# A change to a kernel

A Trainium2 kernel in raw Bass for eight cores. Each change is traced through the code before it is run; then its result is given, and at the end why.

## The inputs

From the reference program:

~~~python
D_MODEL = 1024
BATCH = 8
SEQ = 4096
DEPTH = 1
D_FF = 2816
D_A = D_MODEL
D_B = D_MODEL
GROUP = 128
CONV_A = 31
CONV_B = 3
EPS = 1e-6
SPLITS = (D_A, 2 * D_A, 2 * D_A + D_B, 2 * D_A + 2 * D_B, 2 * D_A + 3 * D_B, 2 * D_A + 3 * D_B + D_MODEL)
D_IN = 2 * D_A + 3 * D_B + 2 * D_MODEL
kernel_name = "macaron_gated_conformer_shortconv_hybrid"
def setup_inputs(seed: int = 0) -> dict:
    key = jax.random.key(seed)
    ks = jax.random.split(key, 24)
    f32 = jnp.float32
    def nrm(k, shape, fan_in):
        return jax.random.normal(k, shape, f32) * (fan_in ** -0.5)
    def gain(k, shape):
        return 1.0 + 0.01 * jax.random.normal(k, shape, f32)
    L = DEPTH
    return {
        "x": jax.random.normal(ks[0], (BATCH, SEQ, D_MODEL), f32),
        "ffn1_norm": gain(ks[1], (L, D_MODEL)),
        "ffn1_w_gate": nrm(ks[2], (L, D_MODEL, D_FF), D_MODEL),
        "ffn1_w_up": nrm(ks[3], (L, D_MODEL, D_FF), D_MODEL),
        "ffn1_w_down": nrm(ks[4], (L, D_FF, D_MODEL), D_FF),
        "mix_norm": gain(ks[5], (L, D_MODEL)),
        "w_in": nrm(ks[6], (L, D_MODEL, D_IN), D_MODEL),
        "a_dw_w": nrm(ks[7], (L, CONV_A, D_A), CONV_A),
        "a_dw_b": 0.01 * jax.random.normal(ks[8], (L, D_A), f32),
        "a_ln_g": gain(ks[9], (L, D_A)),
        "a_ln_b": 0.01 * jax.random.normal(ks[10], (L, D_A), f32),
        "a_w_out": nrm(ks[11], (L, D_A, D_MODEL), D_A),
        "b_conv_w": nrm(ks[12], (L, CONV_B, D_B), CONV_B),
        "b_w_out": nrm(ks[13], (L, D_B, D_MODEL), D_B),
        "w_o": nrm(ks[14], (L, D_MODEL, D_MODEL), D_MODEL),
        "ffn2_norm": gain(ks[15], (L, D_MODEL)),
        "ffn2_w_gate": nrm(ks[16], (L, D_MODEL, D_FF), D_MODEL),
        "ffn2_w_up": nrm(ks[17], (L, D_MODEL, D_FF), D_MODEL),
        "ffn2_w_down": nrm(ks[18], (L, D_FF, D_MODEL), D_FF),
        "final_norm": gain(ks[19], (D_MODEL,)),
    }
~~~

## The kernel

This version passes the check below. Parts that the changes do not touch are left out, as marked.

~~~python
import numpy as np
import concourse.bass as bass
import concourse.mybir as mybir
from contextlib import ExitStack
from concourse.bass_utils import run_bass_kernel_spmd
F32 = mybir.dt.float32
BF16 = mybir.dt.bfloat16
ALU = mybir.AluOpType
AF = mybir.ActivationFunctionType
N_CORES = 8
D = 1024
KC = 8
SEQ = 4096
W = 1024
NB = W // 512
NT = SEQ // W
FF = 2816
FC = FF // 128
DN = 11
CA = 31
CB = 3
HA = CA - 1
HB = CB - 1
EPS = 1e-6
V_FFN1, V_MIX, V_FFN2, V_FINAL = 0, 8, 16, 24
V_ADWB, V_ALNG, V_ALNB, V_ADW = 32, 40, 48, 56
V_BCW = V_ADW + 8 * CA
NV = V_BCW + 8 * CB
RING = 6 // NB
NSLOT = 6
NFP = 5
NSTG = 8
NSQ = 2
NABUF = 2
# ... lines 35 to 40 stand in the diff
RESIDENT = [u for u in UNITS if u[:2] in ((0, 1), (NT - 1, 2))]
HALVED = [u[0] for n, ph in enumerate(PHASES) for u in ph[:1] if u[:2] == (n - 1, 2)]
def span(a):
    if isinstance(a, tuple) and len(a) == 3:
        return a[2] * 512, a[2] * 512 + 512
    return 0, W
def tile(a):
    return a[0] if isinstance(a, tuple) else a
def merged_key(t, e):
    return (t, 0, e) if t in HALVED else t
def parts(t, which):
    return [u for u in UNITS if u[:2] == (t, which)]
# ... lines 53 to 60 left out
    kind, i = pid_key
    if kind in ("gu1", "dn1"):
# ... lines 63 to 84 left out
    for (kind, i), n in PID.items():
        out[n] = np.concatenate(seqs[kind][16 * i:16 * i + 16], axis=1)
    return out
def pack_vecs(inp):
    v = np.zeros((128, NV), np.float32)
    def col(a):
        return np.asarray(a, np.float32).reshape(8, 128).T
# ... lines 92 to 101 left out
    v[:, V_BCW:V_BCW + 8 * CB] = bcw.reshape(CB, 8, 128).transpose(2, 1, 0).reshape(128, 8 * CB)
    return v
MM = 216.0 * NB
SLACK = 400.0
COST_PE = {"f": 16 * MM, "d": 22 * MM, "head": 16 * MM, "tail": 24 * MM, "g": 16 * MM, "m": 16 * MM, "o": 8 * MM,
# ... lines 107 to 113 stand in the diff
    pe = [0.0]
    dve = [0.0]
    taps = []
# ... lines 117 to 122 stand in the diff
    def put(kind, a, b=0):
        order.append((kind, a, b))
# ... lines 125 to 135 stand in the diff
            tap()
    def head():
        if heads and len(taps) <= 12:
            t, j = heads[0]
            if ready["um"] >= t and (t == 0 or ready["ln"] >= 8 * (t - 1) + j):
                heads.pop(0)
                fill(pe[0] + COST_PE["head"])
                put("head", t, j)
                taps.extend((t, j, k) for k in range(1, CA))
    def flush():
        while late and late[0][0] <= 0:
            put(*late.pop(0)[1])
    def main(kind, a, b):
        fill(pe[0] + cost(COST_PE, kind, a))
        put(kind, a, b)
        for x in late:
            x[0] -= 1
        flush()
        head()
        pe[0] = max(pe[0], dve[0] - (RING - 1) * 8 * MM)
    def unit(u, nxt, same, um_for, fin_for, merged):
# ... lines 157 to 163 stand in the diff
                late.append([2, ("os", merged, f + 1)])
                if f == 6:
# ... lines 166 to 171 stand in the diff
                if f == 5:
                    ready["um"] = 0
# ... lines 174 to 188 stand in the diff
                put("um", um_for, d - 1)
        if u == LAST:
            for x in late:
                x[0] = 0
            flush()
# ... lines 194 to 214 stand in the diff
                norm["l2"] = True
            elif norm["la"] == KC:
                put("lp", t, 0)
                put("lp", t, 1)
# ... lines 219 to 244 stand in the diff
        if t not in HALVED:
            for i in range(2):
                put("u", nxt, i)
            main("m", t, KC - 1)
# ... lines 249 to 254 left out
        else:
            main("m", t, KC - 1)
            for e in (0, 1):
                a = merged_key(t, e)
                for i in range(KC):
                    main("o", a, i)
                    late.append([2, ("os", a, i)])
                    if i == KC - 1:
                        late.append([2, ("ro", a, 0)])
# ... lines 264 to 274 stand in the diff
        if p == 0:
            heads.extend((0, j) for j in range(KC))
        for n, u in enumerate(ph):
            same = n + 1 < len(ph)
            nxt = UNITS[UNITS.index(u) + 1] if u != LAST else None
            um_for = p + 1 if not same and p + 1 < NT else None
            unit(u, nxt, same, um_for, fin_for, merged)
            merged = None
            fin_for = u if u[1] == 2 else None
        if p < NT:
            while heads and heads[0][0] == p:
                while len(taps) > 12:
                    tap()
                head()
            if p + 1 < NT:
                heads.extend((p + 1, j) for j in range(KC))
# ... lines 291 to 298 stand in the diff
        U_BUF[_u] = (_p + 1) % 2
class Tables:
    def __init__(self, sem):
        self.num = {}
# ... lines 303 to 306 left out
        num = self.num
        self.group = {}
        self.freed = []
        self.fp = {}
        self.fp_freed = []
        self.sq = {}
        self.stg = {}
        self.stg_list = []
        self.stg_prev = []
        entry, counts, owner = 0, [0] * NSTG, [None] * NSTG
        self.store = {}
# ... lines 318 to 320 left out
        for s in ORDER:
# ... lines 322 to 333 left out
            if fps:
                self.fp[s] = len(self.fp_freed)
                self.fp_freed += [(sem[k], v) for k, v in fps]
            if kind in ("xs", "ds", "os"):
                self.sq[s] = len(self.sq)
            if kind in ("rx", "rd", "ro"):
                self.root[s] = len(self.root) + 1
            if kind in ("xs", "ds", "os") and b == 0 or kind == "lp" and b == 0:
                self.stat[s] = len(self.stat_freed)
                if kind == "lp":
# ... lines 344 to 351 stand in the diff
                if entry % NSTG + wide > NSTG:
                    entry += 1
                e = entry % NSTG
                entry += wide
                counts[e] += 16
                self.stg[s] = (e, wide, counts[e])
                self.stg_list.append(s)
# ... lines 359 to 366 stand in the diff
        at = {}
        self.pos = {}
        for i, s in enumerate(ORDER):
            self.pos[s] = i
        for s in ORDER:
# ... lines 372 to 378 stand in the diff
                keys, own = [("tl", c) for c in range(24 * b // 16, (24 * b + 23) // 16 + 1)], (kind, a)
            elif kind in ("g", "m"):
                keys, own = [("gg" if kind == "g" else "yy", b)], (kind, a)
            elif kind == "o":
                keys, own = [("oo", b // 2)], (kind, a)
# ... lines 384 to 414 left out
        for key, n in self.slab.items():
            first.setdefault(n, self.pos[key[0]])
        for n in self.wb:
            self.back_at.setdefault(first[n], []).append(n)
# ... lines 419 to 427 stand in the diff
            return [("d", u, b) for u in parts(tile(a), 1)]
        if kind in ("u", "d") and a[1] == 2:
            return [("o", merged_key(a[0], e), b) for e in (a[2:] if a[0] in HALVED else (0,))]
        if kind == "fin":
# ... lines 432 to 438 stand in the diff
    nc = bass.Bass("TRN2", target_bir_lowering=False)
    xT = nc.dram_tensor("xT", [NT, KC, 128, W], F32, kind="ExternalInput").ap()
    wpack = nc.dram_tensor("wpack", [NSLAB, 128, SLABW], F32, kind="ExternalInput").ap()
    vecs_d = nc.dram_tensor("vecs", [128, NV], F32, kind="ExternalInput").ap()
    outT = nc.dram_tensor("outT", [NT, KC, 128, W], F32, kind="ExternalOutput").ap()
    wbf = nc.dram_tensor("wbf", [NSLAB, 128, SLABW], BF16).ap()
    hs = nc.dram_tensor("hs", [NT, KC, 128, W], F32).ap()
    with ExitStack() as st:
        def sb(name, shape, dt):
            return st.enter_context(nc.sbuf_tensor(name, shape, dt))
        ub = [sb("ub%d" % i, [128, KC, W], BF16) for i in range(2)]
        reg = sb("reg", [128, 24, W], BF16)
        acc = sb("acc", [128, KC, W], F32)
        abuf = [sb("abuf%d" % i, [128, HA + W], F32) for i in range(NABUF)]
        cxb = [sb("cx%d" % i, [128, HB + W], F32) for i in range(NCX)]
# ... lines 454 to 456 left out
        sq = [sb("sq%d" % i, [128, W], BF16) for i in range(NSQ)]
        fp = [sb("fp%d" % i, [128, W], F32) for i in range(NFP)]
        rsX = sb("rsX", [128, W], F32)
# ... lines 460 to 465 left out
        statp = [st.enter_context(nc.psum_tensor("pst%d" % i, [128, W], F32)) for i in range(2 // NB)]
        S = {k: st.enter_context(nc.semaphore("s_" + k)) for k in SEMS}
        s_load = [st.enter_context(nc.semaphore("s_load%d" % i)) for i in range(NSLOT)]
        s_cast = [st.enter_context(nc.semaphore("s_cast%d" % i)) for i in range(NSLOT)]
        s_stage = [st.enter_context(nc.semaphore("s_stage%d" % i)) for i in range(NSTG)]
        s_store = [st.enter_context(nc.semaphore("s_store%d" % i)) for i in range(NST)]
        s_out = st.enter_context(nc.semaphore("s_final"))
        s_back = [st.enter_context(nc.semaphore("s_back%d" % i)) for i in range(NWB)]
        s_x0 = [st.enter_context(nc.semaphore("s_x%d" % i)) for i in range(KC)]
        T = Tables(S)
        num = T.num
        H = W // 2
        act = [reg[:, f, :] for f in range(FC)]
        bact = [reg[:, j, :] for j in range(8)]
        aact = [reg[:, 8 + j, :] for j in range(8)]
        mm = [reg[:, 16 + j, :] for j in range(8)]
# ... lines 482 to 491 left out
        def staged(s):
            e, _, count = T.stg[s]
            return s_stage[e], count
        def chunk(s):
            e, wide, _ = T.stg[s]
            return stage[:, e * 512:(e + wide) * 512]
        def wblk(n, c):
# ... lines 499 to 509 stand in the diff
        def rs_for(s):
            kind, a, _ = s
            lo, hi = span(a)
            if kind == "um":
                return rsM[a % 2][:]
            if kind == "fin":
                return rs2[:, lo:hi]
            return (rsX if a[1] == 1 else rs2)[:, lo:hi]
        def root_for(s):
            kind, a, _ = s
            if kind == "um":
# ... lines 521 to 531 stand in the diff
        def roots_before(s):
            found = []
            for half in range(*span(s[1]), 512):
                prev = [o for o in ORDER[:T.pos[s]] if o[0] in ("rx", "rd", "ro") and span(o[1])[0] <= half < span(o[1])[1]
# ... lines 536 to 543 left out
        def tensor_program(pe):
            def block(out, lhs, rhs, first, last, a=None):
                lo, hi = span(a)
# ... lines 547 to 553 left out
            def warm(n):
                for _ in range(n):
                    pe.matmul(ring[RING - 1][:, 0:512], lhsT=ones[:], rhs=act[0][:, 0:512], start=True, stop=True)
            pe.wait_ge(S["ones"], 1)
            pe.wait_ge(S["zero"], 1)
            warm(8)
            for s in ORDER:
# ... lines 561 to 572 stand in the diff
                    else:
                        r = eight(ps(g), n, 0, u, a)
                    r.then_inc(S["gate"], 1)
                    if g + 1 >= RING:
                        pe.wait_ge(*T.freed[g + 1 - RING])
                    eight(ps(g + 1), n, 8, u, a).then_inc(S["up"], 1)
                elif kind == "d":
                    g = T.group[s]
                    pe.wait_ge(*T.freed[g - RING])
                    for f in range(FC):
# ... lines 583 to 588 left out
                        r = block(ps(g), wblk(n, c), act[f], f == 0, f == FC - 1, a)
                    r.then_inc(S["down"], 1)
                elif kind in ("xs", "ds", "os"):
                    if s in T.stat and T.stat[s]:
# ... lines 593 to 599 stand in the diff
                    u = [ub[a % 2][:, k, :] for k in range(KC)]
                    g = T.group[s]
                    pe.wait_ge(*landed(n))
                    if b == 0:
                        pe.wait_ge(S["um"], num["um", a, 7])
                    pe.wait_ge(*T.freed[g - RING])
                    eight(ps(g), n, 8, u).then_inc(S["ag"], 1)
                    pe.wait_ge(*T.freed[g + 1 - RING])
                    eight(ps(g + 1), n, 0, u).then_inc(S["av"], 1)
                elif kind == "tail":
                    u = [ub[a % 2][:, k, :] for k in range(KC)]
                    g = T.group[s]
                    for part, name in enumerate(("bxp", "bcp", "bb")):
                        pe.wait_ge(*T.freed[g + part - RING])
# ... lines 614 to 620 left out
                elif kind == "lp":
                    s0 = ("lp", a, 0)
                    g = T.group[s0]
                    if b == 0:
                        pe.wait_ge(*T.freed[g - RING])
                        pe.wait_ge(*T.stat_freed[T.stat[s] - 1])
                    for j in range(4 * b, 4 * b + 4):
                        pe.wait_ge(S["la"], 2 * num["la", a, j])
# ... lines 629 to 631 left out
                elif kind == "g":
# ... lines 633 to 636 left out
                    pe.wait_ge(*T.freed[g - RING])
                    eight(ps(g), n, 0, u).then_inc(S["ga"], 1)
                    pe.wait_ge(*T.freed[g + 1 - RING])
                    eight(ps(g + 1), n, 8, u).then_inc(S["gb"], 1)
                elif kind == "m":
# ... lines 642 to 644 left out
                    if b == 0:
                        pe.wait_ge(S["aact"], num["ln", a, 7])
                        pe.wait_ge(S["bact"], num["tail", a, 7])
                    pe.wait_ge(*T.freed[g - RING])
                    eight(ps(g), n, 0, aact).then_inc(S["ya"], 1)
                    pe.wait_ge(*T.freed[g + 1 - RING])
                    eight(ps(g + 1), n, 8, bact).then_inc(S["yb"], 1)
                elif kind == "o":
                    n = T.slab[s, ("oo", b // 2)]
                    g = T.group[s]
                    pe.wait_ge(*landed(n))
                    pe.wait_ge(*T.freed[g - RING])
                    for k in range(KC):
                        if b == 0 and (k == 0 or k > 5):
# ... lines 659 to 668 stand in the diff
                if kind in ("xs", "ds", "os"):
# ... lines 670 to 678 stand in the diff
                    elif kind == "ds":
                        d = ("d", a, b)
                        ac.wait_ge(S["h"], num[d])
                        src = acc[:, b, lo:hi] if a in RESIDENT else chunk(d)
                    else:
                        o = ("o", a, b)
                        ac.wait_ge(S["h2"], num[o])
                        src = acc[:, b, lo:hi] if tile(a) == NT - 1 else chunk(o)
# ... lines 687 to 692 stand in the diff
                    for p in roots_before(s):
                        ac.wait_ge(*scaled(p))
                    ac.wait_ge(S["stat"], T.sq[x, a, 7] + 1)
                    ac.activation(out=rs_of(s), in_=statp[0][:, lo:hi], func=AF.Sqrt, bias=EPS, scale=1.0).then_inc(S["root"], 1)
                elif kind == "f":
                    i = T.fp[s]
                    lo, hi = span(a)
                    if i >= NFP:
                        ac.wait_ge(*T.fp_freed[i - NFP])
                    ac.wait_ge(S["gate"], n)
                    ac.activation(out=fp[i % NFP][:, lo:hi], in_=ps(T.group[s])[:, lo:hi], func=AF.Silu).then_inc(S["silu"], 1)
                elif kind == "head":
                    i = T.fp[s]
                    buf = abuf[(n - 1) % NABUF]
                    ac.wait_ge(*T.fp_freed[i - NFP])
                    ac.wait_ge(S["ag"], n)
                    ac.activation(out=fp[i % NFP][:], in_=ps(T.group[s])[:], func=AF.Tanh, scale=0.5).then_inc(S["th"], 1)
                    if n > NABUF:
                        ac.wait_ge(S["tap"], HA * (n - NABUF))
# ... lines 712 to 716 left out
                    ac.activation(out=buf[:, 0:HA], in_=ahist[:, b, :], func=AF.Copy).then_inc(S["hin"], 1)
                    ac.wait_ge(S["glu"], n)
                    ac.wait_ge(S["hin"], n)
                    ac.activation(out=ahist[:, b, :], in_=buf[:, W:W + HA], func=AF.Copy).then_inc(S["hout"], 1)
                    if a == 0:
                        ac.wait_ge(S["half"], 1)
                        ac.wait_ge(S["um"], num["um", 0, 7])
                        ac.wait_ge(*stored(("d", (0, 1), b)))
                    else:
                        ac.wait_ge(S["aact"], num["ln", a - 1, b])
                    ac.activation(out=acc[:, b, :], in_=buf[:, 0:W], func=AF.Identity, scale=col(V_ADW + b * CA),
                                  bias=col(V_ADWB + b)).then_inc(S["tap0"], 1)
                elif kind == "tail":
                    i = T.fp[s]
                    buf = cxb[(n - 1) % NCX]
                    ac.wait_ge(*T.fp_freed[i - NFP])
                    ac.wait_ge(S["bxp"], n)
                    ac.activation(out=fp[i % NFP][:], in_=ps(T.group[s])[:], func=AF.Copy).then_inc(S["bx"], 1)
                    if n > NCX:
                        ac.wait_ge(S["bact"], n - NCX)
                    if a == 0:
                        ac.wait_ge(S["hist"], 2)
                    else:
                        ac.wait_ge(S["cout"], n - KC)
                    ac.activation(out=buf[:, 0:HB], in_=bhist[:, b, :], func=AF.Copy).then_inc(S["cin"], 1)
# ... lines 742 to 747 stand in the diff
                    ac.wait_ge(S["tap"], HA * num["head", a, b])
                    ac.activation(out=aact[b], in_=acc[:, b, :], func=AF.Square).then_inc(S["la"], 1)
                    ac.activation(out=mm[b], in_=acc[:, b, :], func=AF.Copy).then_inc(S["la"], 1)
                elif kind == "l1":
                    ac.wait_ge(S["lp"], 2 * n)
# ... lines 753 to 759 stand in the diff
                elif kind == "g":
                    i = T.fp[s]
                    ac.wait_ge(*T.fp_freed[i - NFP])
                    ac.wait_ge(S["ga"], n)
                    ac.activation(out=fp[i % NFP][:], in_=ps(T.group[s])[:], func=AF.Tanh, scale=0.5).then_inc(S["tha"], 1)
                    ac.wait_ge(*T.fp_freed[i + 1 - NFP])
                    ac.wait_ge(S["gb"], n)
                    ac.activation(out=fp[(i + 1) % NFP][:], in_=ps(T.group[s] + 1)[:], func=AF.Tanh, scale=0.5).then_inc(S["thb"], 1)
        def last_unit(t):
            return PHASES[t][-1]
        def vector_program(ve):
# ... lines 771 to 777 left out
            for s in ORDER:
                kind, a, b = s
                n = num[s]
                if kind == "f":
                    lo, hi = span(a)
# ... lines 783 to 788 left out
                    ve.tensor_tensor(out=act[b][:, lo:hi], in0=fp[T.fp[s] % NFP][:, lo:hi], in1=ps(T.group[s] + 1)[:, lo:hi],
                                     op=ALU.mult).then_inc(S["act"], 1)
                elif kind == "d":
                    lo, hi = span(a)
                    x = acc[:, b, lo:hi] if a in RESIDENT else chunk(s)
# ... lines 794 to 800 stand in the diff
                elif kind in ("rx", "rd", "ro"):
                    ve.wait_ge(S["root"], T.root[s])
                    ve.reciprocal(out=rs_of(s), in_=rs_of(s)).then_inc(S["rstd"], 1)
                elif kind in ("u", "um", "fin"):
                    ve.wait_ge(S["rstd"], T.root[root_for(s)])
                    if kind == "fin":
                        lo, hi = span(a)
                        if a not in RESIDENT:
                            ve.wait_ge(*staged(s))
                        src = acc[:, b, lo:hi] if a in RESIDENT else chunk(s)
                        out, gain = src, V_FINAL
                    elif kind == "um":
                        if b == 0 and a >= 2:
                            ve.wait_ge(S["gb"], num["g", a - 2, 7])
                        if b == 0:
                            ve.wait_ge(S["up"], num["f", um_after(a), FC - 1])
                        if a > 0:
                            ve.wait_ge(*staged(s))
                        out, gain = ub[a % 2][:, b, :], V_MIX
# ... lines 820 to 832 stand in the diff
                        else:
                            ve.wait_ge(*staged(s))
                            src = chunk(s)
                    ve.scalar_tensor_tensor(out=out, in0=src, scalar=col(gain + b), in1=rs_for(s), op0=ALU.mult,
                                            op1=ALU.mult).then_inc(S[kind], 1)
                elif kind == "head":
                    i = T.fp[s]
                    buf = abuf[(n - 1) % NABUF]
# ... lines 841 to 847 left out
                elif kind == "tap":
                    j, k = b
                    h = num["head", a, j]
                    buf = abuf[(h - 1) % NABUF]
                    if k == 1:
                        ve.wait_ge(S["tap0"], h)
                    else:
                        ve.wait_ge(S["tap"], n - 1)
                    ve.scalar_tensor_tensor(out=acc[:, j, :], in0=buf[:, k:k + W], scalar=col(V_ADW + j * CA + k),
                                            in1=acc[:, j, :], op0=ALU.mult, op1=ALU.add).then_inc(S["tap"], 1)
# ... lines 858 to 881 stand in the diff
                    ve.wait_ge(S["mean"], n)
                    ve.tensor_tensor(out=lnr, in0=nmr, in1=nmr, op=ALU.mult).then_inc(S["msq"], 1)
                    ve.wait_ge(S["msq"], n)
                    ve.tensor_tensor(out=lnr, in0=ps(T.group["lp", a, 0])[:], in1=lnr, op=ALU.subtract).then_inc(S["var"], 1)
# ... lines 886 to 892 left out
                elif kind == "ln":
                    ve.wait_ge(S["la"], 2 * num["la", a, b])
                    ve.tensor_tensor(out=acc[:, b, :], in0=acc[:, b, :], in1=lnr, op=ALU.mult).then_inc(S["lmul"], 1)
                    ve.wait_ge(S["lmul"], n)
                    ve.wait_ge(S["nmr"], num["l2", a, 0])
                    ve.tensor_tensor(out=acc[:, b, :], in0=acc[:, b, :], in1=nmr, op=ALU.add).then_inc(S["ladd"], 1)
                elif kind == "m":
# ... lines 900 to 902 left out
                    ve.wait_ge(S["tha"], num["g", a, b])
                    ve.wait_ge(S["ya"], n)
                    ve.scalar_tensor_tensor(out=p[:], in0=p[:], scalar=1.0, in1=ps(g)[:], op0=ALU.add, op1=ALU.mult).then_inc(S["t1"], 1)
                    ve.wait_ge(S["thb"], num["g", a, b])
                    ve.wait_ge(S["yb"], n)
                    ve.scalar_tensor_tensor(out=q[:], in0=q[:], scalar=1.0, in1=ps(g + 1)[:], op0=ALU.add, op1=ALU.mult).then_inc(S["t2"], 1)
                    if b == 0:
                        ve.wait_ge(S["ladd"], num["ln", a, 7])
                    ve.wait_ge(S["t1"], n)
                    ve.wait_ge(S["t2"], n)
                    ve.tensor_tensor(out=mm[b], in0=p[:], in1=q[:], op=ALU.add).then_inc(S["mm"], 1)
                elif kind == "o":
                    ve.wait_ge(*staged(s))
                    ve.wait_ge(S["out"], n)
                    lo, hi = span(a)
                    out = acc[:, b, lo:hi] if tile(a) == NT - 1 else chunk(s)
                    if tile(a) == NT - 1:
                        ve.wait_ge(S["aact"], num["ln", tile(a), b])
# ... lines 921 to 926 stand in the diff
                t = p[0] - 1
                return (S["yb"], num["m", t, 7]) if f == 0 else (S["out"], num["o", merged_key(t, 1), 7])
            if i == 0 or f > 0 or UNITS[i - 1][:2] == u[:2]:
# ... lines 930 to 941 left out
        def gpsimd_program(po):
            for i, s in enumerate(ORDER):
                kind, a, b = s
                for n in T.load_at.get(i, []):
                    if T.casts[n]:
                        if n >= NSLOT:
# ... lines 948 to 975 stand in the diff
                    sp.wait_ge(*landed(n))
                    if w >= NWB:
                        sp.wait_ge(s_back[w % NWB], 16 * (w // NWB))
                    sp.dma_start(out=wbf[PID[T.slabs[n]]], in_=slots[n % NSLOT][:]).then_inc(s_back[w % NWB], 16)
                for n in T.load_at.get(i, []):
                    if not T.casts[n]:
                        key = T.slabs[n]
                        sp.wait_ge(*T.released[n - NSLOT][:2])
                        if n - NSLOT in T.wb:
                            sp.wait_ge(*written(T.slabs[n - NSLOT]))
                        sp.wait_ge(*written(key))
                        sp.dma_start(out=slots[n % NSLOT][:], in_=wbf[PID[key]]).then_inc(s_load[n % NSLOT], 16)
                for m in T.stage_at.get(i, []):
                    t = T.stg_list[m]
                    kind, a, b = t
                    for o in T.stg_prev[m]:
                        if o[0] == "xs":
                            sp.wait_ge(S["sq"], T.sq[o] + 1)
                        elif o[0] in ("u", "um"):
                            sp.wait_ge(S[o[0]], num[o])
                        elif o in T.store:
                            sp.wait_ge(*stored(o))
                            if o[0] == "d":
                                sp.wait_ge(S["sq"], T.sq["ds", o[1], o[2]] + 1)
                            elif o[0] == "o":
                                sp.wait_ge(S["sq"], T.sq["os", o[1], o[2]] + 1)
                        else:
                            sp.wait_ge(S["h2"], num[o])
                    for o in T.sources(t):
                        sp.wait_ge(*stored(o))
                    lo, hi = span(a)
# ... lines 1007 to 1011 left out
                if s[:2] == ("fin", LAST):
                    lo, hi = span(LAST)
# ... lines 1014 to 1040 left out
~~~

## The check

Each version is built for the chip and then run in the instruction-level simulator with its race detector on. The run must end, and the outputs must be finite and agree with the reference within bounds. A version can fail by a data race, a semaphore race, a deadlock, NaN or inf, wrong values, a read of memory that it has not written, or a refusal by the build. The simulator fills memory that was never written with NaN and refuses most reads of bytes that still belong to an earlier tile. The race detector takes semaphore waits and drains, with what follows from them, as order. Queue order serves between TensorE's matmuls and transposes, except in the row-tile case below; on another engine it does not order a compute instruction's write after an earlier compute instruction's read, whatever the distance. It also counts as data races, when nothing orders them, two engines on one PSUM bank and 32-partition quadrant, reads included; two matmuls from different row tiles of one tiling mode into one bank and quadrant; and two Pool instructions in which different Q7 cores both read or both write the same 16 partitions, the cores being counted from each operand's start partition. A wait on an engine's compute instruction covers its earlier compute instructions. Most reads of SBUF or PSUM bytes last written under another tensor's name are refused, padding included.

## Change 1, to the kernel above

~~~diff
--- before.py
+++ after.py
@@ -35,6 +35,8 @@
 NCX = 1
 NST = 8
 NWB = 6
+NHEAD = 4
+LANDS = 8000.0
 PHASES = [[(1, 1), (2, 1)], [(3, 1, 0), (0, 2)], [(3, 1, 1), (1, 2)], [(2, 2, 0), (2, 2, 1)], [(3, 2, 0), (3, 2, 1)]]
 UNITS = [(0, 1)] + [u for ph in PHASES for u in ph]
 LAST = UNITS[-1]
@@ -107,7 +109,7 @@
            "xs": MM, "ds": MM, "os": MM, "lp": 8 * MM}
 _TT = (W + 145) / 0.96
 _ST = (W + 207) / 0.96
-COST_DVE = {"f": _TT, "d": _TT, "u": _ST, "um": _ST, "fin": _ST, "head": _TT, "tail": 2 * _TT + 2 * _ST + (W / 2 + 150) / 0.96,
+COST_DVE = {"f": _TT, "d": _TT, "u": _ST, "um": _ST, "fin": _ST, "head": _TT, "tail": _TT, "tb": 2 * _ST + _TT,
             "l1": 3 * _TT, "l2": W * 6.4 + _TT, "ln": 2 * _TT, "m": 3 * _TT, "o": _TT, "rx": W * 6.4, "rd": W * 6.4, "ro": W * 6.4}
 def plan():
     order = []
@@ -117,6 +119,7 @@
     heads = []
     late = []
     ready = {"um": -1, "ln": -1}
+    clock = []
     def cost(table, kind, a):
         c = table.get(kind, 0.0)
         return c / 2 + (80.0 if table is COST_DVE else 0.0) if c and span(a) != (0, W) else c
@@ -125,11 +128,17 @@
         pe[0] += cost(COST_PE, kind, a)
         if kind in COST_DVE:
             at = pe[0] if kind in COST_PE else 0.0
+            if kind == "tail":
+                at -= 8 * MM
             dve[0] = max(dve[0], at) + cost(COST_DVE, kind, a)
+        if kind == "sw":
+            ready["ln"] = 8 * a + b
+        clock.append((pe[0], dve[0]))
     def tap():
         t, j, k = taps.pop(0)
         order.append(("tap", t, (j, k)))
         dve[0] += _ST
+        clock.append((pe[0], dve[0]))
     def fill(until):
         dve[0] = max(dve[0], pe[0])
         while taps and dve[0] + _ST <= until + SLACK:
@@ -157,7 +166,7 @@
         first_xs = 3 if merged is None else 11
         every = 2 if merged is None else 1
         other = nxt is not None and nxt[:2] == u[:2] and same
-        for f in range(FC):
+        for f in range(NHEAD if u == (0, 1) else 0, FC):
             main("f", u, f)
             if merged is not None and f < 7:
                 main("o", merged, f + 1)
@@ -166,6 +175,7 @@
                     late.append([2, ("ro", merged, 0)])
             if fin_for is not None and 1 <= f < 9:
                 put("fin", fin_for, f - 1)
+                late.append([2, ("fs", fin_for, f - 1)])
             if u == (1, 1) and 2 <= f < 6:
                 put("um", 0, 2 * f - 4)
                 put("um", 0, 2 * f - 3)
@@ -174,15 +184,17 @@
             if other and 6 <= f < 14:
                 put("u", nxt, f - 6)
             if nxt is not None and nxt[1] == 1 and nxt[2:] != (1,):
+                if u == (0, 1):
+                    first_xs, every = NHEAD + 1, 1
                 if first_xs <= f < first_xs + 8 * every and (f - first_xs) % every == 0:
                     put("xs", nxt[0], (f - first_xs) // every)
                 if f == 20:
                     put("rx", nxt[0])
         for d in range(KC):
             main("d", u, d)
-            late.append([1, ("ds", u, d)])
+            late.append([2, ("ds", u, d)])
             if d == KC - 1:
-                late.append([1, ("rd", u, 0)])
+                late.append([2, ("rd", u, 0)])
             if same and not other:
                 put("u", nxt, d)
             elif um_for is not None and d > 0:
@@ -194,21 +206,14 @@
             for k in range(KC):
                 put("fin", u, k)
     def mixer(t, nxt, um_for, fin_for):
-        fill(pe[0] + COST_PE["tail"])
-        put("tail", t, 0)
-        if um_for is not None:
-            put("um", um_for, KC - 1)
-            ready["um"] = um_for
-        for x in late:
-            x[0] = 0
-        flush()
+        whole = [0]
         norm = {"la": 0, "lp": False, "l2": False, "ln": 0}
         def norm_step(forced):
             if norm["l2"]:
-                for _ in range(3):
+                for _ in range(2):
                     if norm["ln"] < KC:
                         put("ln", t, norm["ln"])
-                        ready["ln"] = 8 * t + norm["ln"]
+                        late.append([1, ("sw", t, norm["ln"])])
                         norm["ln"] += 1
             elif norm["lp"]:
                 put("l2", t)
@@ -219,26 +224,38 @@
                 put("l1", t)
                 norm["lp"] = True
             else:
-                while forced and taps:
+                while forced and taps and taps[0][0] == t:
                     tap()
-                whole = taps[0][1] if taps else KC
                 for _ in range(4):
-                    if norm["la"] < whole:
+                    if norm["la"] < whole[0]:
                         put("la", t, norm["la"])
                         norm["la"] += 1
-        norm_step(False)
-        for j in range(1, KC):
-            main("tail", t, j)
+        for j in range(KC):
+            whole[0] = taps[0][1] if taps and taps[0][0] == t else KC
+            fill(pe[0] + COST_PE["tail"] - 8 * MM)
+            put("tail", t, j)
+            for x in late:
+                x[0] -= 1
+            if j == 0 and um_for is not None:
+                put("um", um_for, KC - 1)
+                ready["um"] = um_for
+            flush()
             norm_step(j >= 3)
+            if taps:
+                tap()
+            put("tb", t, j)
+            if j >= 3:
+                head()
+            pe[0] = max(pe[0], dve[0] - (RING - 1) * 8 * MM)
         main("g", t, 0)
         norm_step(True)
         for i in range(1, KC):
             main("g", t, i)
             norm_step(True)
             if fin_for is not None:
-                put("fin", fin_for, i - 1)
-                if i == KC - 1:
-                    put("fin", fin_for, i)
+                for k in range(i - 1, i + 1 if i == KC - 1 else i):
+                    put("fin", fin_for, k)
+                    late.append([2, ("fs", fin_for, k)])
             if i < KC - 1:
                 main("m", t, i - 1)
         main("m", t, KC - 2)
@@ -264,11 +281,14 @@
                     if e == 1 and i >= 4:
                         put("u", nxt, 2 * i - 8)
                         put("u", nxt, 2 * i - 7)
-    for k in range(KC):
-        put("xs", 0, k)
-    put("rx", 0)
-    for k in range(KC):
-        put("u", (0, 1), k)
+    for e in (0, 1):
+        for k in range(KC):
+            put("xs", (0, 0, e), k)
+        put("rx", (0, 0, e))
+        for k in range(KC):
+            put("u", (0, 1, e), k)
+        for f in range(NHEAD):
+            main("f", (0, 1, e), f)
     unit((0, 1), (1, 1), True, None, None, None)
     fin_for = merged = None
     for p, ph in enumerate(PHASES):
@@ -291,8 +311,8 @@
             mixer(p, PHASES[p + 1][0], p + 1 if p + 1 < NT else None, fin_for)
             fin_for = None
             merged = None if p in HALVED else p
-    return order
-ORDER = plan()
+    return order, clock
+ORDER, CLOCK = plan()
 U_BUF = {(0, 1): 1}
 for _p, _ph in enumerate(PHASES):
     for _u in _ph:
@@ -344,8 +364,8 @@
                     self.stat_freed.append((sem["mean"], n // 2 + 1))
                 else:
                     self.stat_freed.append((sem["root"], len(self.root) + 1))
-            staged = kind in ("xs", "um", "fin") or kind in ("u", "d") and a not in RESIDENT or kind == "o"
-            if kind in ("xs", "um") and a == 0 or kind == "fin" and a in RESIDENT:
+            staged = kind in ("xs", "um", "fin") or kind in ("u", "d") and a[:2] != (0, 1) and a not in RESIDENT or kind == "o"
+            if kind in ("xs", "um") and tile(a) == 0 or kind == "fin" and a in RESIDENT:
                 staged = False
             if staged:
                 wide = (span(a)[1] - span(a)[0]) // 512
@@ -359,8 +379,8 @@
                 self.stg_prev.append([o for n, o in enumerate(owner[e:e + wide]) if o is not None and (n == 0 or o != owner[e])])
                 for n in range(wide):
                     owner[e + n] = s
-            if kind == "d" and a[:2] != (NT - 1, 2) or kind == "fin" and a != LAST or kind == "o" and tile(a) != NT - 1:
-                self.store[s] = len(self.store)
+            if kind == "ds" and a[:2] != (NT - 1, 2) or kind == "fs" or kind == "os" and tile(a) != NT - 1:
+                self.store[{"ds": "d", "fs": "fin", "os": "o"}[kind], a, b] = len(self.store)
         self.slabs = []
         self.slab = {}
         self.released = []
@@ -372,7 +392,7 @@
             kind, a, b = s
             if kind in ("f", "d"):
                 keys = [("gu%d" % a[1], b)] if kind == "f" else [("dn%d" % a[1], c) for c in range(22 * b // 16, (22 * b + 21) // 16 + 1)]
-                own = (kind, a)
+                own = (kind, (0, 1) if a[:2] == (0, 1) else a)
             elif kind == "head":
                 keys, own = [("hd", b)], (kind, a)
             elif kind == "tail":
@@ -419,9 +439,16 @@
         self.stage_at = {}
         at = 0
         for m, s in enumerate(self.stg_list):
-            i = max([self.pos[o] + 1 for o in self.stg_prev[m]] + [self.pos[o] + 12 for o in self.sources(s)] + [0])
-            at = max(at, min(i, self.pos[s]))
+            free = max([self.after(o, 1000.0 if o[0] in ("xs", "u", "um") or o not in self.store else LANDS) for o in self.stg_prev[m]]
+                       + [self.after(o, LANDS) for o in self.sources(s)] + [0])
+            at = max(at, min(free, self.pos[s]))
             self.stage_at.setdefault(at, []).append(m)
+    def after(self, s, ns):
+        i = self.pos[s]
+        until = max(CLOCK[i]) + ns
+        while i < len(ORDER) - 1 and CLOCK[i][0] < until:
+            i += 1
+        return i
     def sources(self, s):
         kind, a, b = s
         if kind == "um" or kind == "o":
@@ -432,7 +459,7 @@
             return [("d", a, b)]
         return []
 SEMS = ["gate", "up", "silu", "act", "down", "h", "av", "ag", "th", "hin", "hout", "tap0", "glu", "tap", "bxp", "bcp", "bb",
-        "bx", "cin", "cout", "cx", "v", "bact", "ga", "gb", "tha", "thb", "ya", "yb", "t1", "t2", "mm", "out", "h2",
+        "bx", "cin", "cout", "cx", "v0", "v", "bact", "ga", "gb", "tha", "thb", "ya", "yb", "t1", "t2", "mm", "out", "h2",
         "sq", "stat", "root", "rstd", "u", "um", "fin", "la", "lp", "mean", "msq", "var", "lvar", "lroot", "lrs", "nmr", "lmul", "ladd", "aact",
         "ones", "zero", "hist", "vec", "half"]
 def build():
@@ -499,11 +526,13 @@
             return slots[n % NSLOT][:, (c % 16) * 128:(c % 16 + 1) * 128]
         def col(c):
             return vecs[:, c:c + 1]
+        def u_buf(a):
+            return 1 if a[:2] == (0, 1) else U_BUF[a]
         def rs_of(s):
             kind, a, _ = s
             lo, hi = span(a)
             if kind == "rx":
-                return rsX[:]
+                return rsX[:, lo:hi]
             if kind == "ro":
                 return rs2[:, lo:hi]
             return (rsM[a[0] % 2] if a[1] == 1 else rs2)[:, lo:hi]
@@ -521,11 +550,13 @@
                 return ("rd", parts(a, 1)[-1], 0)
             if kind == "fin":
                 return ("rd", a, 0)
+            if a[:2] == (0, 1):
+                return ("rx", (0, 0, a[2]), 0)
             return ("rx", a[0], 0) if a[1] == 1 else ("ro", merged_key(*(a + (0,))[::2]), 0)
         def scaled(s):
             kind, a, _ = s
             if kind == "rx":
-                return S["u"], num["u", parts(a, 1)[-1], 7]
+                return S["u"], num["u", parts(a, 1)[-1] if tile(a) == a else (0, 1, 1), 7]
             if kind == "ro":
                 return S["u"], num["u", parts(tile(a), 2)[-1] if tile(a) == a else (a[0], 2, a[2]), 7]
             return (S["um"], num["um", a[0], 7]) if a[1] == 1 else (S["fin"], num["fin", a, 7])
@@ -561,12 +592,12 @@
                 kind, a, b = s
                 if kind == "f":
                     n = T.slab[s, ("gu%d" % a[1], b)]
-                    u = [ub[U_BUF[a]][:, k, :] for k in range(KC)]
+                    u = [ub[u_buf(a)][:, k, :] for k in range(KC)]
                     g = T.group[s]
                     pe.wait_ge(*landed(n))
                     if g >= RING:
                         pe.wait_ge(*T.freed[g - RING])
-                    if b == 0:
+                    if b == 0 and a != (0, 1):
                         for k in range(KC):
                             pe.wait_ge(S["u"], num["u", a, k])
                             r = block(ps(g), wblk(n, k), u[k], k == 0, k == KC - 1, a)
@@ -593,7 +624,7 @@
                         pe.wait_ge(*T.stat_freed[T.stat[s] - 1])
                     pe.wait_ge(S["sq"], T.sq[s] + 1)
                     block(statp[0], ones[:], sq[T.sq[s] % NSQ][:], b == 0, b == KC - 1, a).then_inc(S["stat"], 1)
-                    if kind == "xs" and a == 0 and b % 2 == 1:
+                    if kind == "xs" and a == (0, 0, 0) and b % 2 == 1:
                         warm(2 if b < 7 else 10)
                 elif kind == "head":
                     n = T.slab[s, ("hd", b)]
@@ -659,10 +690,16 @@
                             pe.wait_ge(S["mm"], num["m", tile(a), max(k, 5)])
                         r = block(ps(g), wblk(n, 8 * (b % 2) + k), mm[k], k == 0, k == KC - 1, a)
                     r.then_inc(S["out"], 1)
+        def store(ac, s, dst, src):
+            m = T.store[s]
+            if m >= NST:
+                ac.wait_ge(s_store[m % NST], 16 * (m // NST))
+            ac.dma_start(out=dst, in_=src).then_inc(s_store[m % NST], 16)
         def scalar_program(ac):
             ac.dma_start(out=vecs[:], in_=vecs_d).then_inc(S["vec"], 16)
-            for k in (1, 3, 5, 7):
-                ac.dma_start(out=acc[:, k, :], in_=xT[0, k]).then_inc(s_x0[k], 16)
+            for e in (0, 1):
+                for k in (1, 3, 5, 7):
+                    ac.dma_start(out=acc[:, k, e * H:(e + 1) * H], in_=xT[0, k, :, e * H:(e + 1) * H]).then_inc(s_x0[k], 16)
             for s in ORDER:
                 kind, a, b = s
                 n = num[s]
@@ -670,9 +707,9 @@
                     i = T.sq[s]
                     lo, hi = span(a)
                     if kind == "xs":
-                        if a == 0:
-                            ac.wait_ge(s_x0[b], 16)
-                            src = acc[:, b, :]
+                        if tile(a) == 0:
+                            ac.wait_ge(s_x0[b], 16 * (a[2] + 1))
+                            src = acc[:, b, lo:hi]
                         else:
                             ac.wait_ge(*staged(s))
                             src = chunk(s)
@@ -687,6 +724,15 @@
                     if i >= NSQ:
                         ac.wait_ge(S["stat"], i - NSQ + 1)
                     ac.activation(out=sq[i % NSQ][:, lo:hi], in_=src, func=AF.Square).then_inc(S["sq"], 1)
+                    if kind == "ds" and d in T.store:
+                        store(ac, d, hs[a[0], b, :, lo:hi], src)
+                    elif kind == "os" and o in T.store:
+                        store(ac, o, hs[tile(a), b, :, lo:hi], src)
+                elif kind == "fs":
+                    fin = ("fin", a, b)
+                    lo, hi = span(a)
+                    ac.wait_ge(S["fin"], num[fin])
+                    store(ac, fin, outT[a[0], b, :, lo:hi], acc[:, b, lo:hi] if a in RESIDENT else chunk(fin))
                 elif kind in ("rx", "rd", "ro"):
                     x = {"rx": "xs", "rd": "ds", "ro": "os"}[kind]
                     lo, hi = span(a)
@@ -742,6 +788,8 @@
                     ac.wait_ge(S["cx"], n)
                     ac.wait_ge(S["cin"], n)
                     ac.activation(out=bhist[:, b, :], in_=buf[:, W:W + HB], func=AF.Copy).then_inc(S["cout"], 1)
+                    ac.wait_ge(*T.fp_freed[i + 1 - NFP])
+                    ac.activation(out=fp[(i + 1) % NFP][:], in_=buf[:, 0:W], func=AF.Copy, scale=col(V_BCW + b * CB)).then_inc(S["v0"], 1)
                 elif kind == "la":
                     unit = last_unit(a)
                     ac.wait_ge(S["down"], num["d", unit, 7])
@@ -753,7 +801,7 @@
                     ac.activation(out=nmr, in_=statp[0][:], func=AF.Copy).then_inc(S["mean"], 1)
                     ac.wait_ge(S["lvar"], n)
                     ac.activation(out=lnr, in_=lnr, func=AF.Sqrt, bias=EPS, scale=1.0).then_inc(S["lroot"], 1)
-                elif kind == "ln":
+                elif kind == "sw":
                     ac.wait_ge(S["ladd"], n)
                     ac.activation(out=aact[b], in_=acc[:, b, :], func=AF.Silu, bias=col(V_ALNB + b),
                                   scale=col(V_ALNG + b)).then_inc(S["aact"], 1)
@@ -794,7 +842,7 @@
                     if a not in RESIDENT:
                         ve.wait_ge(*staged(s))
                     elif b == 0:
-                        ve.wait_ge(S["sq"], T.sq["xs", 0, 7] + 1 if a == (0, 1) else T.sq["os", merged_key(*(a + (0,))[::2]), 7] + 1)
+                        ve.wait_ge(S["sq"], T.sq["xs", (0, 0, 1), 7] + 1 if a == (0, 1) else T.sq["os", merged_key(*(a + (0,))[::2]), 7] + 1)
                     ve.wait_ge(S["down"], n)
                     ve.scalar_tensor_tensor(out=x, in0=ps(T.group[s])[:, lo:hi], scalar=0.5, in1=x, op0=ALU.mult,
                                             op1=ALU.add).then_inc(S["h"], 1)
@@ -820,13 +868,13 @@
                         src = chunk(s) if a > 0 else acc[:, b, :]
                     else:
                         if b == 0:
-                            if a != (0, 1):
+                            if a[:2] != (0, 1):
                                 ve.wait_ge(*u_after(a))
-                            else:
+                            elif a[2] == 0:
                                 ve.wait_ge(S["vec"], 16)
                         lo, hi = span(a)
-                        out, gain = ub[U_BUF[a]][:, b, lo:hi], V_FFN1 if a[1] == 1 else V_FFN2
-                        if a in RESIDENT:
+                        out, gain = ub[u_buf(a)][:, b, lo:hi], V_FFN1 if a[1] == 1 else V_FFN2
+                        if a in RESIDENT or a[:2] == (0, 1):
                             src = acc[:, b, lo:hi]
                             if a[1] == 2:
                                 ve.wait_ge(S["h2"], num["o", merged_key(*(a + (0,))[::2]), b])
@@ -858,24 +906,27 @@
                 elif kind == "tail":
                     i = T.fp[s]
                     g = T.group[s]
-                    buf, v = cxb[(n - 1) % NCX], fp[(i + 1) % NFP]
-                    wc = V_BCW + b * CB
+                    buf = cxb[(n - 1) % NCX]
                     if n > NCX:
                         ve.wait_ge(S["cout"], n - NCX)
+                        ve.wait_ge(S["v0"], n - NCX)
                     ve.wait_ge(S["bx"], n)
                     ve.wait_ge(S["bcp"], n)
                     ve.tensor_tensor(out=buf[:, HB:HB + W], in0=fp[i % NFP][:], in1=ps(g + 1)[:], op=ALU.mult).then_inc(S["cx"], 1)
-                    ve.wait_ge(*T.fp_freed[i + 1 - NFP])
-                    ve.wait_ge(S["cin"], n)
-                    ve.wait_ge(S["cx"], n)
-                    ve.tensor_scalar_mul(out=v[:], in0=buf[:, 0:W], scalar1=col(wc)).then_inc(S["v"], 1)
+                elif kind == "tb":
+                    i = T.fp["tail", a, b]
+                    g = T.group["tail", a, b]
+                    buf, v = cxb[(n - 1) % NCX], fp[(i + 1) % NFP]
+                    wc = V_BCW + b * CB
+                    ve.wait_ge(S["v0"], n)
                     for k in (1, 2):
-                        ve.wait_ge(S["v"], 3 * (n - 1) + k)
+                        if k == 2:
+                            ve.wait_ge(S["v"], 2 * n - 1)
                         ve.scalar_tensor_tensor(out=v[:], in0=buf[:, k:k + W], scalar=col(wc + k), in1=v[:], op0=ALU.mult,
                                                 op1=ALU.add).then_inc(S["v"], 1)
                     if b == 0:
                         ve.wait_ge(S["down"], num["d", last_unit(a), 7])
-                    ve.wait_ge(S["v"], 3 * n)
+                    ve.wait_ge(S["v"], 2 * n)
                     ve.wait_ge(S["bb"], n)
                     ve.tensor_tensor(out=bact[b], in0=v[:], in1=ps(g + 2)[:], op=ALU.mult).then_inc(S["bact"], 1)
                 elif kind == "l1":
@@ -921,6 +972,8 @@
                     ve.scalar_tensor_tensor(out=out, in0=ps(T.group[s])[:, lo:hi], scalar=0.5, in1=chunk(s), op0=ALU.mult,
                                             op1=ALU.add).then_inc(S["h2"], 1)
         def before_unit(u, f):
+            if u[:2] == (0, 1):
+                return None
             i = UNITS.index(u)
             p = [n for n, ph in enumerate(PHASES) if u == ph[0]]
             if p and p[0] > 0:
@@ -948,28 +1001,16 @@
                             po.wait_ge(*T.released[n - NSLOT][:2])
                             if n - NSLOT in T.wb:
                                 po.wait_ge(*written(T.slabs[n - NSLOT]))
-                        if n in (0, 1):
-                            po.wait_ge(s_x0[4 * n + 2], 16)
-                            po.wait_ge(s_x0[4 * n + 3], 16)
+                        if n == 0:
+                            po.wait_ge(s_x0[6], 16)
+                            po.wait_ge(s_x0[7], 16)
+                        elif n == 1:
+                            po.wait_ge(s_x0[6], 32)
                         po.dma_start(out=slots[n % NSLOT][:], in_=wpack[PID[T.slabs[n]]]).then_inc(s_cast[n % NSLOT], 16)
-                if s in T.store:
-                    m = T.store[s]
-                    lo, hi = span(a)
-                    if m >= NST:
-                        po.wait_ge(s_store[m % NST], 16 * (m // NST))
-                    if kind == "d":
-                        po.wait_ge(S["h"], num[s])
-                        src, dst = acc[:, b, lo:hi] if a in RESIDENT else chunk(s), hs[a[0], b, :, lo:hi]
-                    elif kind == "o":
-                        po.wait_ge(S["h2"], num[s])
-                        src, dst = chunk(s), hs[tile(a), b, :, lo:hi]
-                    else:
-                        po.wait_ge(S["fin"], num[s])
-                        src, dst = acc[:, b, lo:hi] if a in RESIDENT else chunk(s), outT[a[0], b, :, lo:hi]
-                    po.dma_start(out=dst, in_=src).then_inc(s_store[m % NST], 16)
         def sync_program(sp):
-            for k in (0, 2, 4, 6):
-                sp.dma_start(out=acc[:, k, :], in_=xT[0, k]).then_inc(s_x0[k], 16)
+            for e in (0, 1):
+                for k in (0, 2, 4, 6):
+                    sp.dma_start(out=acc[:, k, e * H:(e + 1) * H], in_=xT[0, k, :, e * H:(e + 1) * H]).then_inc(s_x0[k], 16)
             for i, s in enumerate(ORDER):
                 for n in T.back_at.get(i, []):
                     w = T.wb[n]
~~~

### Trace

1. The hunks in order.
 - `NHEAD`, `LANDS` added; cost entry `tb`; `clock` recorded; `tail` shortened.
 - `unit((0,1))` starts f at 4. New kind `fs` follows fin. xs timing shifts, and `late` delays go from 1 to 2.
 - The mixer is rewritten: `whole`, `sw`, `tb`, ln two per step.
 - The opening becomes two 512-column halves: xs, rx, u, f 0..3 for (0,1,e).
 - `Tables`: `staged` and `store` keys, slab owner (0,1), `after()` for staging positions.
 - `v0` semaphore, `u_buf`, `rs_of`, `root_for` and `scaled` handle halves.
 - PE: u wait at b==0 skipped for (0,1).
 - ACT: loads of `acc` split into halves, still on `s_x0[k]`; stores move to ACT; `v0` and `sw` added.
 - DVE: tail split into tail and tb.
 - Pool: stores removed, `s_x0` waits changed. SP: loads of even k split.

2. Tail split, buffer `cxb[0]` (NCX=1). For tail n, DVE writes `buf[:, HB:]` after `cout` n-1 and `v0` n-1. Does the previous `tb` still read buf? `tb` n-1 ends its chain with `ve.wait_ge(S["v"], 2 * n)`, with its own n, before bact, and the next tail follows it in ORDER. That wait orders the reads before the new write. ACT's write of `buf[:, 0:HB]` waits `bact` n-1. ACT's `v0` reads after waiting `cx` n and `cin` n.

3. The `v` counts. `tb` 1: k=1 raises v to 1, k=2 waits 2*1-1=1 and raises it to 2, and bact waits 2. `tb` 8: waits 15, then 16. The k=1 write of v[:] follows `ve.wait_ge(S["v0"], n)`, and ACT took the fp slot after `T.fp_freed[i + 1 - NFP]`. The counts agree.

4. Stores on ACT. `ds` performs Square only after `S["h"]` reached num[d], and then `store` uses the same src. For `os` the wait is `S["h2"]`; `fs` waits `S["fin"]`. The ring of 8 waits `16 * (m // NST)` before reuse, so each s_store semaphore has one DMA in flight. Head of tile 0 waits `stored(("d", (0, 1), b))` on ACT itself. Those stores are issued at `ds`, which precedes the um of unit (1,1), so ACT does not wait on its own later instruction.

5. Opening f blocks. (0,1,0) f 0 waits `S["u"]` per k because a != (0,1). The remaining blocks of that half follow on PE, and (0,1,1) f 0 waits its own u. From f 4 on, b is not 0 and there is no u wait, but PE has already passed the u waits of both halves. The slabs for f 0..3 are shared through `own = (kind, (0, 1) ...)`, four of six slots.

6. First loads. SP runs `for e in (0, 1): for k in (0, 2, 4, 6): sp.dma_start(... xT[0, k, :, e * H:...]).then_inc(s_x0[k], 16)`; ACT does the same for odd k. For k=0 the e=0 DMA is first in the queue and the e=1 DMA is fifth, with no wait between them. Both add 16 to `s_x0[0]`, so two DMAs are in flight on one semaphore.

7. Consumers of it. ACT's xs for (0,0,0) runs `ac.wait_ge(s_x0[b], 16 * (a[2] + 1))`, that is 16, then reads `acc[:, 0, 0:512]`. Can the e=1 DMA satisfy this? The Trainium skill's DMA page says two DMAs on one queue are not ordered in completion, and that two in-flight DMAs sharing a semaphore let the wait pass early, because the later one's engine completions fill the count. With 16 engines, 15 increments from e=0 plus 1 from e=1 make 16 while one engine's share of columns 0:512 is still missing. No other wait stands between the load and the Square.

8. Could the second DMA be held until the first wait? On SP the next instructions after the first DMA are the other loads. On ACT all eight loads precede the ORDER loop. Nothing holds it back, and Pool's `po.wait_ge(s_x0[6], 16)` has the same weakness. The wait for 32 on e=1 is sound, since 32 is the whole count. Before the change each `s_x0[k]` had a single DMA and 16 was its full count.

9. Comparison with the other DMA semaphores: s_store and s_back wait the previous count before reissue, and slots wait `T.released`. Only `s_x0` now carries two unsynchronised increments against an intermediate wait.

10. Mixer order. PE's m 0 waits `S["aact"]` at `num["ln", a, 7]`, and m 0 is emitted after g 1. DVE's m 0 waits `ya`, so all eight ln must stand before m 0 in ORDER. Two ln per step need four steps: tails 6 and 7, then g 0 and g 1. That leaves l2 at tail 5, lp at tail 4, and all la by tail 3.

11. `whole[0]` is fixed at the top of each j, before the forced taps of `norm_step`. If tile t still has taps at the top of j=3, la reaches 8 only at j=4. Then lp falls at 5, l2 at 6, ln 0,1 at 7, 2,3 at g 0, 4,5 at g 1, and m 0 precedes ln 6. DVE would stop at m 0 on `ya` while PE waits for ln 7: a deadlock. At most 12 + 30 = 42 taps can remain entering the mixer, and about six go per tail. Whether some tile has more than roughly 18 left depends on the cost plan, which is not settled here. If the taps end in time, the last `sw` entries flush just after m 0, which is harmless because ACT has no m branch.

12. Weighing. The shared `s_x0` wait is present on every schedule and is met at the first xs: a wait for 16 that increments of either half's DMA can meet. The data race on `acc` is its consequence. The mixer deadlock is possible but later and conditional. The forecast is a semaphore race on `s_x0`.

Verdict before the run: it fails with a semaphore race (chance of passing: 13 in 100).

### Result

The version failed with a semaphore race.

~~~text
SemaphoreRace: Activation (I-16039) waits for semaphore $194 s_x0 >= 16, which can be met by SP (I-23916) (incremented it to 16) and also by SP (I-23920) (incremented it to 32): on hardware the wait may pass after either.
~~~

## Trying a fix

Steps 6 and 7 found it: `s_x0` has two SP DMAs in flight, I-23916 and I-23920, and Activation's I-16039 waits for 16, which either may meet. Each half needs its own semaphore. The ordering hazard of steps 10 and 11 is closed too.

~~~diff
--- before.py
+++ after.py
@@ -257,4 +257,6 @@
                     put("fin", fin_for, k)
                     late.append([2, ("fs", fin_for, k)])
+            while i == 1 and norm["ln"] < KC:
+                norm_step(True)
             if i < KC - 1:
                 main("m", t, i - 1)
@@ -499,5 +501,5 @@
         s_out = st.enter_context(nc.semaphore("s_final"))
         s_back = [st.enter_context(nc.semaphore("s_back%d" % i)) for i in range(NWB)]
-        s_x0 = [st.enter_context(nc.semaphore("s_x%d" % i)) for i in range(KC)]
+        s_x0 = [st.enter_context(nc.semaphore("s_x%d" % i)) for i in range(2 * KC)]
         T = Tables(S)
         num = T.num
@@ -700,5 +702,5 @@
             for e in (0, 1):
                 for k in (1, 3, 5, 7):
-                    ac.dma_start(out=acc[:, k, e * H:(e + 1) * H], in_=xT[0, k, :, e * H:(e + 1) * H]).then_inc(s_x0[k], 16)
+                    ac.dma_start(out=acc[:, k, e * H:(e + 1) * H], in_=xT[0, k, :, e * H:(e + 1) * H]).then_inc(s_x0[KC * e + k], 16)
             for s in ORDER:
                 kind, a, b = s
@@ -709,5 +711,5 @@
                     if kind == "xs":
                         if tile(a) == 0:
-                            ac.wait_ge(s_x0[b], 16 * (a[2] + 1))
+                            ac.wait_ge(s_x0[KC * a[2] + b], 16)
                             src = acc[:, b, lo:hi]
                         else:
@@ -1006,10 +1008,10 @@
                             po.wait_ge(s_x0[7], 16)
                         elif n == 1:
-                            po.wait_ge(s_x0[6], 32)
+                            po.wait_ge(s_x0[KC + 6], 16)
                         po.dma_start(out=slots[n % NSLOT][:], in_=wpack[PID[T.slabs[n]]]).then_inc(s_cast[n % NSLOT], 16)
         def sync_program(sp):
             for e in (0, 1):
                 for k in (0, 2, 4, 6):
-                    sp.dma_start(out=acc[:, k, e * H:(e + 1) * H], in_=xT[0, k, :, e * H:(e + 1) * H]).then_inc(s_x0[k], 16)
+                    sp.dma_start(out=acc[:, k, e * H:(e + 1) * H], in_=xT[0, k, :, e * H:(e + 1) * H]).then_inc(s_x0[KC * e + k], 16)
             for i, s in enumerate(ORDER):
                 for n in T.back_at.get(i, []):
~~~

Sixteen semaphores carry one DMA each, so every wait for 16 is a wait for the full count of its own half; Pool's three waits keep their meaning. Eight more semaphores should fit, since the message numbers `s_x0` 194. The added loop puts every `ln` before `m` 0, for a mixer entered with taps left, and emits nothing otherwise. The main risk is another fault in the rewritten opening or the stores moved to ACT, resting partly on left-out lines. Chance of passing: 68 in 100.

The patched version deadlocked.

~~~text
DeadlockException: Deadlock detected!
simulate(): machine quiescent with 5 timeline(s) still parked — deadlock:
  Core 0: ACT waits for PE, PE waits for ACT.
  Core 0: ACT is stuck at I-18500 (EventSemaphore, just before kernel.py:814): s_ga (Sem124) is 26 and must be >= 27. PE I-14092 (Matmult, kernel.py:581) would add 1, but comes 53 instructions after I-14039, where PE is stuck; 5 more instructions would add to it.
  Core 0: PE is stuck at I-14039 (EventSemaphore, just before kernel.py:581): s_aact (Sem153) is 30 and must be >= 32. ACT I-18509 (Activation, kernel.py:808) would add 1, but comes 9 instructions after I-18500, where ACT is stuck; 1 more instruction would add to it.
[cut]
~~~

### A second try, on top of the first

The semaphore race is gone; the first patch fell short in the mixer. PE, at `m` 0 of tile 3, waits for `s_aact` 32 (four tiles of eight) and sees 30. ACT waits for `s_ga` 27, which is `g` 2 of tile 3 and which PE issues after `m` 0. The missing two are `sw` 6 and 7. The added loop appended them to `late` at count 1, but behind the `fs` of `fin_for`, which carries count 2. `flush` stops at the first entry above 0, so during `m` 0 only `sw` 4 and 5 left, and `g` 2 was placed on ACT ahead of the rest. The loop must run before `fs` is appended; then all four flush behind `m` 0, before `g` 2.

~~~diff
--- before.py
+++ after.py
@@ -253,10 +253,10 @@
             main("g", t, i)
             norm_step(True)
+            while i == 1 and norm["ln"] < KC:
+                norm_step(True)
             if fin_for is not None:
                 for k in range(i - 1, i + 1 if i == KC - 1 else i):
                     put("fin", fin_for, k)
                     late.append([2, ("fs", fin_for, k)])
-            while i == 1 and norm["ln"] < KC:
-                norm_step(True)
             if i < KC - 1:
                 main("m", t, i - 1)
~~~

With the loop ahead of the `fs` append, the `sw` entries of count 1 lead the queue and all leave in the step of `m` 0. ACT has no `m` branch, so it reaches `sw` 6 and 7 without passing `g` 2, and `s_aact` gets to 32. Tiles 0 to 2 already ran past this point. What remains is the tail of the program after mixer 3, which no run has reached, with its halved units, staging and stores. Chance of passing: 77 in 100.

The patched version passed the check.

The run confirms the separate counts and the moved loop together; the patched version was not run on a chip. The patch cures both faults and gives up no part of the change: `m` 0 needs every `ln` anyway. The first try's "is closed too" was false: its loop put `ln` 6 and 7 before DVE's `m` 0 but left their `sw` behind `g` 2 on ACT.

## Why change 1 failed

The rule for the race is in the message and on the Trainium skill's DMA page: the engines of two in-flight DMAs fill one count together, so 16 can be reached while part of the first has not landed. A chip could therefore square stale columns. That is not run. Before the change one DMA per `s_x0[k]` made 16 the full count.

The second fault is an order that closes a cycle between in-order engines. `m` 0 on PE needs all eight `sw` of its tile, and each `sw` needs its `ln` on DVE. So every `ln` must stand before `m` 0, and every `sw` before ACT's `g` 2, which waits for PE work behind `m` 0. The old mixer put three `ln` in a step, gave `aact` in the same entry and counted `whole` after the forced taps. The change made it two, a separate `sw` in `late`, and an earlier count.

The trace in hindsight. The forecast was right. Steps 6 to 8 decided it: two increments per `s_x0[k]`, no wait between, a wait for 16. Step 9's "Only `s_x0`" holds among the DMA semaphores that the step compares.

One number in step 11 is false by the printed costs: "about six go per tail" fits at most the first tail. A tail takes PE 24 * MM = 10368 ns, DVE's `tail` and `tb` take about 5000 ns of that, and a tap costs `_ST`, about 1282 ns, so about four go per later tail, and fewer where an `rd` falls. The bound of roughly 18 taps that rests on it is therefore too high, and the condition for the deadlock is easier to meet than the step says.

Steps 10 and 11 named a deadlock at DVE's `m` 0. The first result did not settle it, but the first try's run bears the condition out for tile 3. Six `sw` had run there, which is the late schedule of step 11: `ln` 6 and 7 came from the added loop, and without that loop they would have stood behind `m` 0 on DVE. Step 12's "possible but later and conditional" was fair, and the condition was met. The loop alone was not enough, as `sw` 6 and 7 were queued behind an `fs`; the patched version puts them ahead of it.

To carry over. When one DMA load is cut into several, check whether the pieces still share a semaphore: an intermediate count does not identify which piece landed unless the later piece is ordered after the earlier one has landed or after the wait for that count. When one step is split over two engines, check the place of both halves in each engine's order, queued entries included, against the first instruction that needs them.
